# A change to a kernel

A Trainium2 kernel in Tile. Each change is traced through the code before it is run; then its result is given, and at the end why.

## The inputs

From the reference program:

~~~python
D_MODEL = 1024
BATCH = 1
SEQ = 1024
DEPTH = 1
CHUNK = 64
LEFT_CHUNKS = 8
BAND = (LEFT_CHUNKS + 1) * CHUNK
Q_BLOCK = 128
MLA_HEADS = 8
MLA_Q_RANK = 256
MLA_KV_RANK = 128
MLA_NOPE = 64
MLA_ROPE = 32
MLA_QK = MLA_NOPE + MLA_ROPE
MLA_V = 64
ROPE_THETA = 10000.0
CA_HEADS = 8
CA_HEAD_DIM = 64
REL_CLIP = 128
D_MIX = MLA_HEADS * MLA_V + CA_HEADS * CA_HEAD_DIM
D_IN = MLA_Q_RANK + MLA_KV_RANK + MLA_ROPE + 3 * CA_HEADS * CA_HEAD_DIM
D_FF = 2816
CONV_WIDTH = 3
N_MOD = 6
EPS = 1e-6
NEG_INF = -1e30
kernel_name = "hybrid_mla_chunkband_convffn_adaln"
_drawn_inputs = setup_inputs
def setup_inputs(seed: int = 0) -> dict:
    key = jax.random.key(seed)
    ks = jax.random.split(key, 24)
    f32 = jnp.float32
    def nrm(k, shape, fan_in):
        return jax.random.normal(k, shape, f32) * (fan_in ** -0.5)
    def gain(k, shape):
        return 1.0 + 0.05 * jax.random.normal(k, shape, f32)
    L = DEPTH
    x = jax.random.normal(ks[0], (BATCH, SEQ, D_MODEL), f32)
    c = jax.random.normal(ks[1], (BATCH, D_MODEL), f32)
    offsets = jax.random.randint(ks[2], (BATCH, 1), 0, 4096, dtype=jnp.int32)
    positions = (offsets + jnp.arange(SEQ, dtype=jnp.int32)[None, :]).astype(jnp.int32)
    return {
        "x": x,
        "c": c,
        "positions": positions,
        "w_ada": nrm(ks[3], (L, D_MODEL, N_MOD * D_MODEL), D_MODEL),
        "b_ada": 0.02 * jax.random.normal(ks[4], (L, N_MOD * D_MODEL), f32),
        "g_attn_norm": gain(ks[5], (L, D_MODEL)),
        "w_in": nrm(ks[6], (L, D_MODEL, D_IN), D_MODEL),
        "g_q_latent": gain(ks[7], (L, MLA_Q_RANK)),
        "g_kv_latent": gain(ks[8], (L, MLA_KV_RANK)),
        "w_q_up": nrm(ks[9], (L, MLA_Q_RANK, MLA_HEADS * MLA_QK), MLA_Q_RANK),
        "w_kv_up": nrm(ks[10], (L, MLA_KV_RANK, MLA_HEADS * (MLA_NOPE + MLA_V)), MLA_KV_RANK),
        "g_mla_q": gain(ks[11], (L, MLA_QK)),
        "g_mla_k": gain(ks[12], (L, MLA_QK)),
        "g_ca_q": gain(ks[13], (L, CA_HEAD_DIM)),
        "g_ca_k": gain(ks[14], (L, CA_HEAD_DIM)),
        "rel_bias": 0.5 * jax.random.normal(ks[15], (L, CA_HEADS, 2 * REL_CLIP + 1), f32),
        "w_out": nrm(ks[16], (L, D_MIX, D_MODEL), D_MIX),
        "g_mlp_norm": gain(ks[17], (L, D_MODEL)),
        "w_up": nrm(ks[18], (L, D_MODEL, 2 * D_FF), D_MODEL),
        "conv_w": nrm(ks[19], (L, CONV_WIDTH, 2 * D_FF), CONV_WIDTH),
        "conv_b": 0.02 * jax.random.normal(ks[20], (L, 2 * D_FF), f32),
        "w_down": nrm(ks[21], (L, D_FF, D_MODEL), D_FF),
    }
def setup_inputs(seed=0):
    import zlib
    import numpy as np
    out = dict(_drawn_inputs(seed))
    spreads = {}
    factors = {'g_attn_norm': 8.0,
     'g_q_latent': 8.0,
     'g_kv_latent': 5.771,
     'g_mla_q': 8.0,
     'g_mla_k': 8.0,
     'g_ca_q': 8.0,
     'g_ca_k': 8.0,
     'conv_b': 18.254,
     'g_mlp_norm': 6.295}
    for name, (base, spread) in spreads.items():
        noise = np.random.default_rng([zlib.crc32(name.encode()), seed]).standard_normal(out[name].shape)
        drawn = base * np.exp(spread * noise) if base else spread * noise
        out[name] = __import__('jax').numpy.asarray(drawn.astype(out[name].dtype))
    for name, factor in factors.items():
        out[name] = (out[name] * factor).astype(out[name].dtype)
    return out
~~~

## The kernel

This version passes the check below. Parts that the changes do not touch are left out, as marked.

~~~python
import contextlib
import math
from contextlib import ExitStack
import numpy as np
import concourse.bacc as bacc
import concourse.bass as bass
import concourse.tile as tile
from concourse import mybir
from concourse.bass_utils import run_bass_kernel_spmd
from concourse.masks import make_identity
F32 = mybir.dt.float32
F32R = mybir.dt.float32r
F16 = mybir.dt.float16
BF16 = mybir.dt.bfloat16
I32 = mybir.dt.int32
AF = mybir.ActivationFunctionType
ALU = mybir.AluOpType
AX = mybir.AxisListType
PSUM = bass.MemoryType.PSUM
MUL, ADD, SUB, MIN, MAX = ALU.mult, ALU.add, ALU.subtract, ALU.min, ALU.max
P = 128
D = 1024
S = 1024
NT = S // P
ND = D // P
FF = 2816
NF = FF // P
EPS = 1e-6
BIG = 1e30
MASK = 2.0 ** 100
QR, KVR, ROPE, NOPE, VD = 256, 128, 32, 64, 64
QK = NOPE + ROPE
HD = 64
NM = QR + KVR + ROPE
GRP = 2
GSTEP, LAG = 2, 4
NPRE = 10
DEPTH = 3
OFF_S, OFF_P, OFF_V = 400, 200, 200
P_BUFS, HL_BUFS, TB = 3, 4, 1
MODE_C = "1111"
MODE_M = "1111"
PSCALE, VSCALE = 2.0 ** 15, 2.0 ** 14
R_CA, R_MLA = 1.9, 0.5
C_C, C_GA, C_GM, C_B, C_GQL, C_GKL = 0, 8, 16, 24, 72, 74
C_CAQ, C_CAK, C_MQ, C_MK = 75, 76, 77, 78
C_INV, C_RQ, C_RK = 79, 95, 127
C_RB = 159
C_CV = 167
NC_PACK = C_CV + 44 * 4
TWO_PI = 2.0 * math.pi
MAGIC = 12582912.0
def _grid(x, q):
    return round(x / q) * q
def layer_kernel(ctx, tc, I, out):
    nc = tc.nc
    pe, act, dve, pool, sp = nc.tensor, nc.scalar, nc.vector, nc.gpsimd, nc.sync
    def f32(ap):
        return ap.bitcast(F32)
    def scale_pool(o, i, s):
        pool.tensor_scalar(o, i, s, 1.0, op0=MUL, op1=MUL)
    def hi_of(eng, o, i):
        if eng == "a":
            act.activation(o, i, AF.Copy)
        elif eng == "p":
            pool.tensor_scalar(o, i, 1.0, 0.0, op0=MUL, op1=ADD)
        else:
            dve.tensor_copy(o, i)
    def lo_of(eng, o, i, hi):
        (pool if eng == "p" else dve).tensor_tensor(o, i, f32(hi), op=SUB)
    cst = ctx.enter_context(tc.tile_pool(name="cst", bufs=1))
    dram = ctx.enter_context(tc.tile_pool(name="dram", bufs=1, space=bass.MemoryType.DRAM))
    oT_d = dram.tile([ND, P, S], F32, name="oT_d")
    part_d = dram.tile([NT, P, D], F32, name="part_d")
    ga_d = dram.tile([P, D], F32, name="ga_d")
    x1_d = dram.tile([NT, P, D], F32, name="x1_d")
    g_d = dram.tile([7, NF // 2, P, 512], F32, name="g_d")
    pk = cst.tile([P, C_CV], F32, name="pk")
    sp.dma_start(pk[:], I["pack"][:, :C_CV])
    pos_i = cst.tile([P, NT], I32, name="pos_i")
    ident = cst.tile([P, P], F32, name="ident")
    make_identity(nc, ident)
    ones = cst.tile([P, P], F32, name="ones")
    pool.memset(ones[:], 1.0)
    nhalf = cst.tile([P, 1], F32, name="nhalf")
    pool.memset(nhalf[:], -0.5)
    modT = cst.tile([P, 4, ND], F32, name="modT")
    cs = cst.tile([P, ND], F32, name="cs")
    act.activation(cs[:], pk[:, C_C:C_C + ND], AF.Silu)
    gk_ca = cst.tile([P, 1], F32, name="gk_ca")
    dve.scalar_tensor_tensor(gk_ca[:], pk[:, C_CAQ:C_CAQ + 1], -(HD ** -0.5),
                             pk[:, C_CAK:C_CAK + 1], op0=MUL, op1=MUL)
    gk_m = cst.tile([P, 1], F32, name="gk_m")
# ... lines 94 to 96 left out
    anchor = {}
    def rsqrt_mean(r, ss, n, cols=None):
        sc = ss if cols is None else ss[:, cols]
        pool.tensor_scalar(sc, sc, 1.0 / n, EPS, op0=MUL, op1=ADD)
        anchor["r"] = pool.tensor_tensor(r, ss, nhalf[:].to_broadcast(list(r.shape)), op=ALU.pow).ins
    right = tc.tile_pool(name="hw", bufs=1, side="right")
    hw = right.__enter__()
    att_pg = tc.tile_pool(name="apg", bufs=1, side="left")
    apg = att_pg.__enter__()
    tabq = apg.tile([P, NT, 64], F32, name="tabq")
    tabk = apg.tile([P, NT, 64], F32, name="tabk")
    kr = apg.tile([P, NT, ROPE], F32, name="kr")
    ssr = cst.tile([P, NT], F32, name="ssr")
    psA = tc.tile_pool(name="psA", bufs=1, space=PSUM)
    ps = psA.__enter__()
    startp = tc.tile_pool(name="start", bufs=1, side="left")
    st = startp.__enter__()
    def rtile(name, shape=(P, 512), dt=F32):
        return apg.tile(list(shape), dt, name=name, tag="R", bufs=4)
    def qtile(name):
        return apg.tile([P, 512], F32, name=name, tag="sq", bufs=2)
    def atile(name):
        return apg.tile([P, 512], F32, name=name, tag="A", bufs=4)
    def pgtile(shape, dt, name):
        return apg.tile(shape, dt, name=name, tag="pg", bufs=6)
    def gemm3(pt, pairs, start=True, stop=True):
        n = len(pairs)
        for i, (sh, sl, mh, ml) in enumerate(pairs):
            pe.matmul(pt, sh, mh, start=(start and i == 0), stop=False)
            pe.matmul(pt, sh, ml, start=False, stop=False)
            last = pe.matmul(pt, sl, mh, start=False, stop=(stop and i == n - 1))
        anchor["pe"] = last.ins
    trail = []
    def gemm3_f(pt, pairs, step=GSTEP):
        n, w = len(pairs), pt.shape[-1]
        for i0 in range(0, n, step):
            part = pairs[i0:i0 + step]
            if len(trail) > LAG:
                with tc.issue_after(trail[-1 - LAG]):
                    gemm3(pt, part, i0 == 0, i0 + step >= n)
            else:
                gemm3(pt, part, i0 == 0, i0 + step >= n)
            yield 3 * len(part) * max(107, w / 2.4 + 2.5)
    def load_w(*a, **k):
        tiles = []
        for _ in load_steps(tiles, *a, **k):
            pass
        return tiles
    def load_steps(tiles, name, src, ncol, he="a", ssw=None):
        for k in range(ND):
            if ncol <= 256:
                w = hw.tile([P, 2, 256], F32R, name=f"{name}s{k}", tag="ws", bufs=16)
                hi, lo = w[:, 0, :ncol], w[:, 1, :ncol]
            else:
                wh = hw.tile([P, 512], F32R, name=f"{name}h{k}", tag="ws", bufs=16)
                wl = hw.tile([P, 512], F32R, name=f"{name}l{k}", tag="ws", bufs=16)
                hi, lo = wh[:, :ncol], wl[:, :ncol]
            for c0 in range(0, ncol, 256):
                c = slice(c0, min(c0 + 256, ncol))
                raw = hw.tile([P, 256], F32, name=f"{name}r{k}_{c0}", tag="wr", bufs=3)
# ... lines 157 to 167 left out
    def load_ada(dd, c):
        w = st.tile([P, 2, 512], F32, name=f"adaw_{dd}_{c}", tag="wa", bufs=5)
        anchor["ada"] = sp.dma_start(w[:], I["w_ada_a"][dd][:, 2 * c:2 * c + 2]).ins
        wada[dd, c] = w
# ... lines 172 to 174 left out
    ssx = cst.tile([P, NT], F32, name="ssx")
    rx = cst.tile([P, NT], F32, name="rx")
    for t in range(NT):
        xt = pgtile([P, D], F32, f"x{t}") if t < 4 else st.tile([P, D], F32, name=f"x{t}", tag="x", bufs=4)
        sp.dma_start(xt[:], I["x"][t * P:(t + 1) * P, :])
        xs.append(xt)
    for t in range(NT):
        xt = xs[t]
        junk = st.tile([P, D], mybir.dt.bfloat16, name=f"xj{t}", tag="hv", bufs=2)
# ... lines 184 to 186 left out
    def mod_transpose(src, k, h, row, pspool, psum_tag, pb, hpool, tag, tmp, nbuf, veng, leng):
        pt = pspool.tile([P, 512], F32, name=f"ht_ps{row}_{k}_{h}", tag=psum_tag, bufs=pb)
        for j in range(4):
            pe.transpose(pt[:, j * P:(j + 1) * P], src(j), ident[:])
        pg = hpool.tile([P, 2, 512], F32R, name=f"hT{row}_{k}_{h}", tag=tag, bufs=nbuf)
        a, b = modT[:, row, k:k + 1], modT[:, row + 1, k:k + 1]
        anchor["act"] = act.activation(pg[:, 0], pt[:], AF.Identity, scale=a, bias=b).ins
        v = tmp.tile([P, 512], F32, name=f"hv{row}_{k}_{h}", tag="hv", bufs=2)
# ... lines 195 to 203 left out
    qk0 = [ps.tile([P, 1024], F32, name=f"qk0_{i}", tag="S", bufs=2) for i in range(2)]
    accs = {}
    ssw0 = cst.tile([P, ND], F32, name="ssw0")
    wv0, wv0r = [], []
    def wv0_load():
        with tc.issue_after(anchor["ada"]):
            for k in range(ND):
                r = st.tile([P, 256], F32, name=f"wv0_r{k}", tag="wvr", bufs=8)
                anchor["sp"] = sp.dma_start(r[:], I["w_v"][0][:, k, :]).ins
                wv0r.append(r)
    def wv0_split(k):
        w = hw.tile([P, 2, 256], F32R, name=f"wv0_s{k}", tag="ws", bufs=16)
        junk = st.tile([P, 512], F32, name=f"wv0_j{k}", tag="wvj", bufs=1)
        with tc.issue_after(anchor["lov"]), tc.issue_after(anchor["lop"]):
            hi_of("v", w[:, 0], wv0r[k][:])
            lo_of("p", w[:, 1], wv0r[k][:], w[:, 0])
            dve.tensor_tensor_reduce(junk[:, :256], wv0r[k][:], wv0r[k][:], 1.0, 0.0, MUL, ADD,
                                     accum_out=ssw0[:, k:k + 1])
        wv0.append((w[:, 0], w[:, 1]))
    def ada_pair(dd):
        acc = rtile(f"adacc_{dd}")
        for k in range(ND):
            w = wada[dd, k // 2][:, k % 2]
            if k == 0:
                dve.tensor_scalar(acc[:], w, cs[:, 0:1], None, op0=MUL)
            else:
                dve.scalar_tensor_tensor(acc[:], w, cs[:, k:k + 1], acc[:], op0=MUL, op1=ADD)
        accs[dd] = acc
    ada_pair(0)
    for d in range(ND):
# ... lines 234 to 240 left out
        pt = ps.tile([P, 512], F32, name=f"p_ada{d}", tag="mm", bufs=2)
        for i in range(2):
            c0 = half * 256 + i * P
            pe.matmul(pt[:, i:i + 1], accs[dd][:, c0:c0 + P], ones[:, 0:1], start=True, stop=True)
        tmp = cst.tile([P, 1], F32, name=f"adat{d}", tag="adat", bufs=2)
        dve.tensor_scalar(tmp[:], pt[:, 0:1], pk[:, C_B + 8 + d:C_B + 9 + d], 1.0, op0=ADD, op1=ADD)
# ... lines 247 to 260 left out
    att = tc.tile_pool(name="att", bufs=1, side="left", reuse_waits="tile")
    at = att.__enter__()
    vscale = {}
    def pow2_scale(nm, ssw, b2, n, fac):
        t = cst.tile([P, 3, ND], F32, name=f"vs{nm}")
        dve.tensor_tensor(t[:, 0, :n], ssw, b2, op=MUL)
        pt = ps.tile([P, 512], F32, name=f"vsp{nm}", tag="mm", bufs=2)
        pe.matmul(pt[:, :n], ones[:], t[:, 0, :n], start=True, stop=True)
        dve.tensor_reduce(t[:, 1, 0:1], pt[:, :n], axis=AX.X, op=ADD)
        dve.tensor_scalar(t[:, 1, 0:1], t[:, 1, 0:1], fac, 1e-30, op0=MUL, op1=ADD)
        pool.tensor_tensor(t[:, 1, 1:2], t[:, 1, 0:1], nhalf[:], op=ALU.pow)
        ab = cst.tile([P, 2], F32, name=f"vab{nm}")
# ... lines 273 to 279 left out
    hb = cst.tile([P, ND], F32, name="hb")
    dve.tensor_tensor(hb[:], modT[:, 1, :], modT[:, 1, :], op=MUL)
    hb2 = cst.tile([P, ND], F32, name="hb2")
    dve.tensor_tensor(hb2[:], modT[:, 0, :], modT[:, 0, :], op=MUL)
    dve.scalar_tensor_tensor(hb[:], hb[:], 1.0 / D, hb2[:], op0=MUL, op1=ADD)
    gb2 = cst.tile([P, 1], F32, name="gb2")
    dve.tensor_tensor(gb2[:], pk[:, C_GKL:C_GKL + 1], pk[:, C_GKL:C_GKL + 1], op=MUL)
    def qk_norm(src_psum, nm, qn, j0, eng=pool):
        raw = rtile(f"raw{nm}")
        act.activation(raw[:], src_psum, AF.Copy)
        sq = qtile(f"sq{nm}")
        anchor["act"] = act.activation(sq[:], raw[:], AF.Square).ins
        ss = cst.tile([P, 8], F32, name=f"ss{nm}", tag="ss", bufs=4)
        r = cst.tile([P, 8], F32, name=f"r{nm}", tag="rr", bufs=4)
        dve.tensor_reduce(ss[:], sq[:].rearrange("p (a b) -> p a b", a=8), axis=AX.X, op=ADD)
        rsqrt_mean(r[:], ss[:], HD)
        eng.tensor_tensor(qn[:, j0:j0 + 2, :].rearrange("p t (a b) -> p (t a) b", a=4),
                           raw[:].rearrange("p (a b) -> p a b", a=8),
                           r[:].unsqueeze(2).to_broadcast([P, 8, HD]), op=MUL)
    def proj2(pt, t0, w, ncol):
        for i in range(2):
            h, j = divmod(t0 + i, 4)
            sl = slice(j * P, (j + 1) * P)
            yield from gemm3_f(pt[:, i * ncol:(i + 1) * ncol],
                               [(hT[k, h][:, 0, sl], hT[k, h][:, 1, sl]) + w[k] for k in range(ND)])
    qns, vts = {}, {}
    ahead = {}
    def coming(key):
        if key not in ahead:
            tiles, ssw = [], None
            if key == "m":
                g = load_steps(tiles, "wm_", I["w_m"], NM)
            elif key[0] == "q":
                g = load_steps(tiles, f"wq{key[2]}_", I["w_qk"][int(key[2])], 256)
            else:
                ssw = cst.tile([P, ND], F32, name=f"ssw{key[1]}")
                g = load_steps(tiles, f"wv{key[1]}_", I["w_v"][int(key[1])], 256, ssw=ssw)
            ahead[key] = g, tiles, ssw
        return ahead[key]
    def one_ahead(key):
        g, tiles, _ = coming(key)
        if len(tiles) < (4 if key == "m" else ND):
            with tc.issue_after(anchor["act"]):
                next(g)
    def weights(key):
        g, tiles, ssw = coming(key)
        with tc.issue_after(anchor["act"]):
            for _ in g:
                pass
        return tiles, ssw
    def f_qk(p):
        with tc.issue_after(r_last):
            w, _ = weights(f"qk{p}")
        for h in range(2):
            qns[p, h] = pgtile([P, 4, 256], F32, f"qn{p}_{h}")
        for t in range(0, NT, 2):
            pt = ps.tile([P, 512], F32, name=f"ipq{p}_{t}", tag="mm", bufs=2)
            yield from proj2(pt, t, w, 256)
            qk_norm(pt[:], f"{p}_{t}", qns[p, t // 4], t % 4)
    def f_v(pp):
        w, ssw = weights(f"v{pp}") if pp else (wv0, ssw0)
        for t in range(0, NT, 2):
            h, j = divmod(t, 4)
            if t == 0:
                for i in range(2):
                    vts[2 * pp + i] = apg.tile([P, NT, 2, 2, 64], F16, name=f"v{2 * pp + i}", tag="v16", bufs=3)
            pt = ps.tile([P, 512], F32, name=f"ipv{pp}_{t}", tag="mm", bufs=2)
# ... lines 347 to 360 left out
    ex = cst.tile([P, 1], F32, name="ex")
    with tc.issue_after(anchor["act"]):
        act.activation(ex[:], nhalf[:], AF.Exp)
    def f_ada():
        steps = [(m, n, k) for m in (2, 3, 4) for n in range(2) for k in range(ND)]
        wt = {}
        def load(i):
            if i < len(steps):
                m, n, k = steps[i]
                wt[i] = atile(f"aw{m}_{n}_{k}")
                c0 = m * D + n * 512
                with tc.issue_after(anchor["sp"]):
                    sp.dma_start(wt[i][:], I["w_ada"][k * P:(k + 1) * P, c0:c0 + 512])
        for i in range(2):
# ... lines 375 to 377 left out
        for i, (m, n, k) in enumerate(steps):
            if k == 0:
                acc = atile(f"aacc{m}_{n}")
            load(i + 2)
            with tc.issue_after(anchor["dve"]):
                if k == 0:
                    dve.tensor_scalar(acc[:], wt[i][:], cs[:, 0:1], None, op0=MUL)
# ... lines 385 to 390 left out
            pt = ps.tile([P, 512], F32, name=f"p_ada{m}_{n}", tag="mm", bufs=2)
# ... lines 392 to 396 left out
            else:
                for j in range(4):
                    pe.matmul(pt[:, j:j + 1], acc[:, j * P:(j + 1) * P], ones[:, 0:1], start=True, stop=True)
                act.activation(modT[:, 3 if m == 3 else 2, 4 * n:4 * n + 4], pt[:, 0:4], AF.Copy)
            yield 0
# ... lines 402 to 405 left out
    def gate_bcast(pt, acc, c0, w, alloc):
        br = alloc(f"brow{c0}")
        sp.dma_start(br[0:1, :w], I["b_ada"][:, c0:c0 + w])
        dve.tensor_tensor(acc[0:1, :w], acc[0:1, :w], br[0:1, :w], op=ADD)
        pe.matmul(pt, ones[:], acc[:, :w], start=True, stop=True)
    latT, lat = {}, {}
    def rope_apply(o, x, tab, t, nh, tmp, eng=pool):
        a = tmp[:, 0:nh * 32].rearrange("p (a b) -> p a b", a=nh)
        b = tmp[:, nh * 32:2 * nh * 32].rearrange("p (a b) -> p a b", a=nh)
        ct = tab[:, t:t + 1, 0:32].to_broadcast([P, nh, 32])
        sn = tab[:, t:t + 1, 32:64].to_broadcast([P, nh, 32])
        eng.tensor_tensor(a, x, ct, op=MUL)
        eng.tensor_tensor(b, x, sn, op=MUL)
        eng.tensor_tensor(o[:, :, 0:16], a[:, :, 0:16], b[:, :, 16:32], op=SUB)
        eng.tensor_tensor(o[:, :, 16:32], a[:, :, 16:32], b[:, :, 0:16], op=ADD)
    def f_m():
# ... lines 422 to 424 left out
        for t in range(NT):
            h, j = divmod(t, 4)
            sl = slice(j * P, (j + 1) * P)
            pt = ps.tile([P, 512], F32, name=f"mp_{t}", tag="mm", bufs=2)
            yield from gemm3_f(pt[:, :NM], [(hT[k, h][:, 0, sl], hT[k, h][:, 1, sl]) + w[k] for k in range(ND)])
            raw = rtile(f"lat_{t}")
            act.activation(raw[:, :NM], pt[:, :NM], AF.Copy)
            sq = qtile(f"msq_{t}")
            ss = cst.tile([P, 2], F32, name=f"mss_{t}", tag="ss", bufs=4)
            r = cst.tile([P, 2], F32, name=f"mr_{t}", tag="rr", bufs=4)
# ... lines 435 to 443 left out
            if t == 5:
                up_raw(0, atile)
            if t == 3:
                yield from lat_pages(0)
    def lat_pages(h):
        for b in range(3):
            ptt = ps.tile([P, 512], F32, name=f"lt_ps{h}_{b}", tag="T", bufs=TB)
            for jj in range(4):
                pe.transpose(ptt[:, jj * P:(jj + 1) * P], lat[4 * h + jj][:, b * P:(b + 1) * P], ident[:])
            pg = pgtile([P, 2, 512], F32R, f"latT{h}_{b}")
            gain = pk[:, C_GQL + b:C_GQL + b + 1]
            act.activation(pg[:, 0], ptt[:], AF.Copy, scale=gain)
            dve.scalar_tensor_tensor(pg[:, 1], ptt[:], gain, f32(pg[:, 0]), op0=MUL, op1=SUB)
            latT[b, h] = pg
            yield 436
    def rope_tables():
        cnt = [0]
        buf = [pgtile([P, 8, NT, 16], F32, f"rt{i}") for i in range(2)]
        def T():
            n = cnt[0] % 10
            cnt[0] += 1
            return buf[n // 8][:, n % 8]
        keep = (buf[1][:, 6], buf[1][:, 7])
        def rnd(src, q, o=None):
            o = T() if o is None else o
            dve.tensor_scalar(o, src, q, MAGIC, op0=MUL, op1=ADD)
            dve.tensor_scalar(o, o, MAGIC, None, op0=SUB)
            return o
        def fma(n, c, b):
            o = T()
            dve.scalar_tensor_tensor(o, n, c, b, op0=MUL, op1=ADD)
            return o
# ... lines 476 to 478 left out
        def reduce(src):
            n = rnd(src, 1.0 / TWO_PI)
            yield
            r = fma(n, -p1, src)
            r = fma(n, -p2, r)
            yield
            return fma(n, -p3, r)
        pf = cst.tile([P, NT], F32, name="pf")
# ... lines 487 to 528 left out
    G = {}
    def g4(shape, dt, name):
        return G["4"].tile(shape, dt, name=name, tag="G4", bufs=8)
    def g3(shape, dt, name):
        return G["3"].tile(shape, dt, name=name, tag="G3", bufs=16)
    mq, mk, mv = {}, {}, {}
    upraw, wo_n0, oca_in = {}, [], {}
    def up_raw(gr, alloc):
        rs = [alloc(f"wqr{gr}_{k}") for k in range(2)] + [alloc(f"wkr{gr}")]
        for k in range(2):
            sp.dma_start(rs[k][:], I["w_qu"][gr][:, k, :])
        sp.dma_start(rs[2][:], I["w_kvu"][gr])
        upraw[gr] = rs
    def up_scale(gr):
        raw = upraw[gr][2]
        ssw = cst.tile([P, 1], F32, name=f"sswm{gr}")
        junk = qtile(f"wkj{gr}")
        act.activation(junk[:, 0:256].rearrange("p (a b) -> p a b", a=4),
                       raw[:].rearrange("p (a b) -> p a b", a=4)[:, :, NOPE:], AF.Square, accum_out=ssw[:])
        vscale["m", gr] = pow2_scale(f"m{gr}", ssw[:], gb2[:], 1, float(KVR))
    def f_up(gr):
        if gr == 0:
            right.__exit__(None, None, None)
            for i in "4v3":
                G["cm" + i] = tc.tile_pool(name="gp" + i, bufs=1, side="right", reuse_waits="tile")
# ... lines 554 to 561 left out
        raw = upraw[gr][2]
# ... lines 563 to 565 left out
        if gr == 0:
            up_scale(gr)
            second = lat_pages(1)
        sc = vscale["m", gr][0]
        for t in range(NT):
            h, j = divmod(t, 4)
            sl = slice(j * P, (j + 1) * P)
            if gr == 0 and t == NT - 3:
                up_raw(1, atile)
                up_scale(1)
            if gr == 1 and 2 <= t < 6:
# ... lines 577 to 580 left out
            if t % 2 == 0:
                mq[gr, t // 2] = g3([P, 2, 4, QK], F32, f"qn{gr}_{t}")
                mk[gr, t // 2] = g3([P, 2, 4, QK], F32, f"kn{gr}_{t}")
                mv[gr, t // 2] = G["v"].tile([P, 2, 4, 2, 64], F16, name=f"vt{gr}_{t}", tag="Gv", bufs=8)
            pt = ps.tile([P, 512], F32, name=f"qu{gr}_{t}", tag="mm", bufs=2)
            yield from gemm3_f(pt[:], [(latT[k, h][:, 0, sl], latT[k, h][:, 1, sl], wq[k][:, 0], wq[k][:, 1])
                                for k in range(2)])
            rq = rtile(f"uqr{gr}_{t}")
            act.activation(rq[:], pt[:], AF.Copy)
            rq4 = rq[:].rearrange("p (a b) -> p a b", a=4)
            sq = qtile(f"usq{gr}_{t}")
            act.activation(sq[:, :384].rearrange("p (a b) -> p a b", a=4), rq4[:, :, :QK], AF.Square)
            ss = cst.tile([P, 8], F32, name=f"uss{gr}_{t}", tag="ss", bufs=4)
            r = cst.tile([P, 8], F32, name=f"ur{gr}_{t}", tag="rr", bufs=4)
# ... lines 595 to 598 left out
            pt = ps.tile([P, 512], F32, name=f"ku{gr}_{t}", tag="mm", bufs=2)
            yield from gemm3_f(pt[:], [(latT[2, h][:, 0, sl], latT[2, h][:, 1, sl], wk[:, 0], wk[:, 1])])
            if gr == 0 and t < 3:
                yield next(second)
            p4 = pt[:].rearrange("p (a b) -> p a b", a=4)
            raw = rtile(f"kraw{gr}_{t}", (P, 516))
            r3 = raw[:, :256].rearrange("p (a b) -> p a b", a=4)
            act.activation(r3, p4[:, :, 0:NOPE], AF.Copy)
# ... lines 607 to 620 left out
    def load_wo(k0, n, he, le, nk=4):
        ws = []
        for k in range(k0, k0 + nk):
            raw = atile(f"wor{k}_{n}")
            sl = slice(n * 512, (n + 1) * 512)
            sp.dma_start(raw[:], I["w_out"][k * P:(k + 1) * P, sl])
            w = g4([P, 2, 512], F32R, f"wo{k}_{n}")
            hi_of(he, w[:, 0], raw[:])
            with tc.issue_after(anchor["hll"]) if le == "v" else contextlib.nullcontext():
                lo_of(le, w[:, 1], raw[:], w[:, 0])
            ws.append(w)
        return ws
    def oca_fetch(t):
        oca_in[t] = rtile(f"cl{t}", (P, 4, P), F32R)
        sp.dma_start(f32(oca_in[t][:]), oT_d[4:8, :, t * P:(t + 1) * P].rearrange("k p t -> p k t"))
    def oca_split(t):
        lo, hi = oca_in[t], rtile(f"ch{t}", (P, 4, P), F32R)
        hi_of("a", hi[:], f32(lo[:]))
        lo_of("p", lo[:], f32(lo[:]), hi[:])
        oca_in[t] = hi, lo
    def f_oca():
        ws = [wo_n0, load_wo(4, 1, "a", "p")]
        for t in range(NT):
# ... lines 644 to 648 left out
            for n in range(2):
                pt = ps.tile([P, 512], F32, name=f"oc{t}_{n}", tag="mm", bufs=2)
# ... lines 651 to 654 left out
    qfix = [[at.tile([P, 512], F32R, name=f"qp{g}{o}") for o in range(2)] for g in range(2)]
    kfix = [at.tile([P, 2, 512], F32R, name=f"kp{n}") for n in range(3)]
    MROW = slice(QK, QK + NT)
    def mask_rows(page, g, second, value):
        v = page[MROW].rearrange("p (t h c) -> p t h c", t=4, h=2)
        pool.memset(f32(v[:, :, 1 - second]), 0.0)
        pool.tensor_scalar(v[:, :, second], ident[MROW, QK + 4 * g:QK + 4 * g + 4].unsqueeze(2).to_broadcast([NT, 4, 64]),
                           value, 0.0, op0=MUL, op1=ADD)
    def page_psum(src, name, rows, tag="T"):
        pt = ps.tile([P, 512], F32, name=f"{name}_ps", tag=tag, bufs=TB)
        with tc.issue_after(first[0]):
            for j in range(4):
                pe.transpose(pt[:rows, j * P:(j + 1) * P], src(j), ident[:])
        return pt
    masked = set()
# ... lines 670 to 672 left out
        if (gain is None, slot) not in masked:
# ... lines 674 to 703 left out
    class Unit:
        def __init__(u, nm, base, rows, pages, vst, g, band, bias, odd, dst_d, vs):
            u.nm, u.base, u.rows, u.pages, u.vst, u.g = nm, base, rows, pages, vst, g
            u.band, u.bias, u.odd, u.dst_d, u.vs = band, bias, odd, dst_d, vs
            u.pt = {}
        def scores(u, i):
# ... lines 710 to 714 left out
            rsum = cst.tile([P, 1], F32, name=f"rs{nm}", tag="rsum", bufs=4)
            ri = cst.tile([P, 1], F32, name=f"ri{nm}", tag="ri", bufs=4)
            with tc.high_priority(offset=OFF_S):
                s = ps.tile([P, 1024], F32, name=f"s{nm}", tag="S", bufs=2)
# ... lines 719 to 725 left out
                if u.band:
                    qh, ql = qpg
                    for x, a in enumerate((qh[u.odd], ql[u.odd])):
                        for c, ko, w, kh in segs:
                            last = pe.matmul(s[:, c:c + w], a[:, q], kpgs[kh][:, u.odd, ko:ko + w],
                                             start=(x == 0), stop=(x == 1))
                else:
                    for a in range(2):
                        for c, ko, w, kh in segs:
                            for b in range(2 - a):
                                rr = slice(0, QK if a or b else QK + NT)
                                last = pe.matmul(s[:, c:c + w], qpg[a][rr, q], kpgs[kh][rr, b, ko:ko + w],
                                                 start=(a == 0 and b == 0), stop=(a == 1))
                trail.append(last.ins)
                sv = s[:, c0:c0 + n]
                m = cst.tile([P, 1], F32, name=f"m{nm}", tag="m", bufs=4)
                if u.band:
# ... lines 743 to 745 left out
                    if n > 256:
                        m0 = cst.tile([P, 1], F32, name=f"m0{nm}", tag="m0", bufs=4)
# ... lines 748 to 753 left out
                else:
                    anchor["dve"] = dve.tensor_reduce(m[:], sv, axis=AX.X, op=MIN).ins
                    if u is units[-1] and i == 7:
                        with tc.issue_after(anchor["dve"]):
                            for f in late:
                                f()
                short = n <= (640 if u.band else 512)
                pieces = [(0, n)] if short else [(0, 512), (512, n)]
                if n <= 640:
                    pr = at.tile([P, 640], F32, name=f"P{nm}", tag="P", bufs=P_BUFS)
# ... lines 764 to 766 left out
            with tc.high_priority(offset=OFF_P):
# ... lines 768 to 771 left out
                else:
                    rp, post = cst.tile([P, 1], F32, name=f"rp{nm}", tag="rp", bufs=4), PSCALE
                    act.activation(rp[:], ri[:], AF.Copy, scale=PSCALE)
                for x, (p0, p1) in enumerate(pieces):
                    w = p1 - p0
                    cnt[0] += 1
                    if not u.band and cnt[0] % 4 == 0:
                        hl = apg.tile([P, 1024], F16, name=f"hl{nm}_{x}", tag="v16", bufs=3)
                    else:
                        hl = at.tile([P, 1280], F16, name=f"hl{nm}_{x}", tag="HL", bufs=HL_BUFS)
# ... lines 782 to 799 left out
                    if i % 2 == 0:
                        pair[0] += 1
                        if u.band or pair[0] % 2:
                            tt = at.tile([P, 20, P], F16, name=f"PT{nm}_{x}", tag="PT", bufs=2)
                        else:
                            tt = apg.tile([P, 16, P], F16, name=f"PT{nm}_{x}", tag="v16", bufs=3)
# ... lines 806 to 812 left out
                    else:
                        with tc.issue_after(anchor["om"]) if u is units[-1] and i == 7 else contextlib.nullcontext():
                            anchor["sp"] = turn().ins
                    for j in range(w // P):
                        where.setdefault(lo + p0 // P + j, []).append((b0 + j, b0 + j + w // P, i % 2))
            return sum(3 * max(107, w / 2.4) for _, _, w, _ in segs)
        def values(u, i):
            if i % 4 == 1:
                u.pv = ps.tile([P, 512], F32, name=f"pv{u.nm}_{u.g}", tag="pv", bufs=1)
# ... lines 822 to 835 left out
            with tc.high_priority(offset=OFF_V):
                for x, (_, j, c, w, mov) in enumerate(todo):
                    dst = u.pv[:, c:c + w]
                    if w > P:
                        dst = dst.rearrange("p (a b) -> p a b", a=2)
                    last = pe.matmul(dst, u.vst(j), mov, start=(x == 0), stop=(x == len(todo) - 1),
                                     skip_group_check=True)
                trail.append(last.ins)
                if i % 4 == 3:
                    final = u is units[-1]
                    dst = rtile(f"o{u.nm}_{u.g}") if final else \
                        at.tile([P, 512], F32, name=f"o{u.nm}_{u.g}", tag="o", bufs=1)
# ... lines 848 to 856 left out
    qlow = [at.tile([P, 512], F32R, name=f"qlow{n}") for n in range(3)]
# ... lines 858 to 862 left out
    held = []
    late = []
    biases = {}
    def load_bias(hd):
        b = apg.tile([P, 256], F32, name=f"bias{hd}", tag="bias", bufs=3)
        with tc.issue_after(anchor["sp"]):
            sp.dma_start(b[:], I["bias"][hd])
        biases[hd] = b
    def mask_bias(hd):
        b = biases[hd]
        dve.tensor_scalar(b[:], b[:], pk[:, C_RB + hd:C_RB + hd + 1], -1.0, op0=SUB, op1=MUL)
        dve.memset(b[0:64, 192:256], BIG)
    pages = {}
    def ca_unit(p, g, o):
        def prep():
            if (p, g, o) == (0, 0, 0):
                load_bias(0)
            if g == 0 and o == 0:
                load_bias(2 * p + 1)
            if g == 1 and o == 0 and p < 3:
                load_bias(2 * p + 2)
            if g == 0:
                mask_bias(2 * p + o)
            if o == 0:
                pages["c", p, g] = ca_pages(p, g)
# ... lines 888 to 897 left out
        def prep():
            q = qk_page(lambda j: mq[gr, (4 * g + j) // 2][:, j % 2, hh, :], f"mq{gr}{hh}_{g}", QK, g, g, None)
            k = qk_page(lambda j: mk[gr, (4 * g + j) // 2][:, j % 2, hh, :], f"mk{gr}{hh}_{g}", QK, g, 2 if g else hh % 2, gk_m[:QK])
            pages[gr, hh, g] = (q, k)
# ... lines 902 to 915 left out
    def fill_step():
        while fillers:
            key, gen = fillers[0]
            try:
                c = next(gen)
            except StopIteration:
                done.add(key)
# ... lines 923 to 928 left out
            if key == "qk1":
                if rope[0] is None:
                    rope[0] = rope_tables()
                with tc.issue_after(anchor["dve"]):
                    next(rope[0], None)
            if key not in ("v0", "up0", "up1", "oca"):
                nside[0] += c
                while nside[0] > 1700:
                    nside[0] -= 1700
                    next(side[0], None)
            return c
        return None
    def need(keys):
        for k in keys:
            while k not in done:
                fill_step()
                if not fillers:
                    break
    debt = [0.0]
    def pace(cost, ratio):
        debt[0] += cost * ratio
        while debt[0] > 0:
            c = fill_step()
            if c is None:
                debt[0] = 0.0
                return
            debt[0] -= c
    with tc.issue_after(anchor["pe"]):
        for _ in range(NPRE):
            fill_step()
    first = [anchor["pe"]]
    units = [ca_unit(p, g, o) for p in range(4) for g in range(2) for o in range(2)]
    units += [mla_unit(gr, hh, g) for gr in range(2) for hh in range(4) for g in range(2)]
    ready = []
    tiles = [(u, i) for u in units for i in range(4 * u.g, 4 * u.g + 4)]
# ... lines 964 to 987 left out
    mlp0 = tc.tile_pool(name="mlp0", bufs=1, side="right", reuse_waits="tile")
    mp = {"a": mlp0.__enter__()}
    MB = {"raw": 4, "w2": 2, "s": 7, "ws": 5, "c": 2, "u": 3}
    goo = tc.tile_pool(name="go", bufs=1, side="right", reuse_waits="tile")
    go = goo.__enter__()
    oh, ol, ox = {}, {}, {}
    def o_load(t):
        ol[t] = go.tile([P, 4, P], F32R, name=f"ol{t}", tag="ol", bufs=4)
        oh[t] = go.tile([P, 4, P], F32R, name=f"oh{t}", tag="oh", bufs=4)
        anchor["ol"] = sp.dma_start(f32(ol[t][:]), oT_d[0:4, :, t * P:(t + 1) * P].rearrange("k p t -> p k t")).ins
        hi_of("a", oh[t][:], f32(ol[t][:]))
        if t < 4:
            lo_of("p", ol[t][:], f32(ol[t][:]), oh[t][:])
        else:
            queue("pool", pool.tensor_tensor, ol[t][:], f32(ol[t][:]), f32(oh[t][:]), op=SUB)
    queued = {}
    def queue(eng, f, *a, **k):
        if eng in queued:
            with tc.issue_after(queued[eng]):
                r = f(*a, **k)
        else:
            r = f(*a, **k)
        queued[eng] = r.ins
    def dq_(f, *a, **k):
        queue("dve", f, *a, **k)
    for t in range(4):
        o_load(t)
    with tc.issue_after(anchor["ol"]):
        held[0]()
    att.__exit__(None, None, None)
    att_pg.__exit__(None, None, None)
    psA.__exit__(None, None, None)
    gbp = tc.tile_pool(name="gB", bufs=1, side="right", reuse_waits="tile")
    gb = gbp.__enter__()
    xpool = tc.tile_pool(name="xp", bufs=1, side="left", reuse_waits="tile")
    xp = xpool.__enter__()
    psB = tc.tile_pool(name="psB", bufs=1, space=PSUM, reuse_waits="tile")
    ps2 = psB.__enter__()
    gmbc = xp.tile([P, D], F32, name="gmbc")
    hpl = tc.tile_pool(name="h2p", bufs=1, side="left", reuse_waits="tile")
    h2p = hpl.__enter__()
    tbp = tc.tile_pool(name="tb", bufs=1, side="left", reuse_waits="tile")
    tb = tbp.__enter__()
    B, v0, hpools = {}, {}, {}
    def mod_T(k, h):
        pt = ps2.tile([P, 512], F32, name=f"ht_ps2_{k}_{h}", tag="hT", bufs=2)
        for j in range(4):
            anchor["tr"] = pe.transpose(pt[:, j * P:(j + 1) * P], xn2[4 * h + j][:, k * P:(k + 1) * P], ident[:]).ins
        v = tb.tile([P, 512], F32, name=f"hv2_{k}_{h}", tag="v", bufs=13)
        act.activation(v[:], pt[:], AF.Identity, scale=modT[:, 2, k:k + 1], bias=modT[:, 3, k:k + 1])
        return v
    def bpage(nm, k, v, le):
        pg = hpools[(nm, k)] if (nm, k) in hpools else h2p.tile([P, 2, 512], F32R, name=f"{nm}_{k}")
        hi_of("a", pg[:, 0], v[:])
        if le == "q":
            dq_(dve.tensor_tensor, pg[:, 1], v[:], f32(pg[:, 0]), op=SUB)
        else:
            lo_of(le, pg[:, 1], v[:], pg[:, 0])
        B[nm, k] = pg
    ss2 = cst.tile([P, NT], F32, name="ss2")
    r2 = cst.tile([P, NT], F32, name="r2")
    xn2 = {}
    cvp = xp.tile([P, NC_PACK - C_CV], F32, name="cvp")
    gabc = gb.tile([P, D], F32, name="gabc")
    def mt(tag, shape, name, dt=F32):
        return mp["a" if tag in ("raw", "w2", "ws") else "b"].tile(list(shape), dt, name=name, tag=tag, bufs=MB[tag])
    def split(src, nm, tag="ws", le="p"):
        w = mt(tag, [P, 2, 512], nm, F32R)
        hi_of("a", w[:, 0], src)
        if le == "d":
            dq_(dve.tensor_tensor, w[:, 1], src, f32(w[:, 0]), op=SUB)
        elif le == "q":
            queue("pool", pool.tensor_tensor, w[:, 1], src, f32(w[:, 0]), op=SUB)
        else:
            lo_of(le, w[:, 1], src, w[:, 0])
        return w
    def product(pt, w, b, add=False, ks=range(4), skip=False, late=False):
        skip = skip or add
        if late:
            for k in ks:
                for x in range(2):
                    pe.matmul(pt, w[:, 0, k * P:(k + 1) * P], B[b, k][:, x], start=(k == 0 and x == 0), stop=False)
            for k in ks:
                last = pe.matmul(pt, w[:, 1, k * P:(k + 1) * P], B[b, k][:, 0], start=False, stop=(k == 3))
            return last.ins
        for k in ks:
            sh, sl = w[:, 0, k * P:(k + 1) * P], w[:, 1, k * P:(k + 1) * P]
            pg = B[b, k]
            pe.matmul(pt, sh, pg[:, 0], start=(k == 0 and not add), stop=False, skip_group_check=skip)
            pe.matmul(pt, sh, pg[:, 1], start=False, stop=False, skip_group_check=skip)
            last = pe.matmul(pt, sl, pg[:, 0], start=False, stop=(k == 3), skip_group_check=skip)
        return last.ins
    def ff_raw(j):
        raw = []
        for i in range(2):
            r = mt("raw", [P, D], f"wu{i}_{j}")
            with tc.issue_after(anchor["wu"]):
                anchor["wu"] = sp.dma_start(r[:], I["w_up"][i * NF + j].rearrange("p k m -> p (k m)")).ins
            raw.append(r)
        return raw
    def ff_load(j):
        raw = ff_raw(j)
        tag = "w2" if j else "ws"
        return raw, split(raw[0][:, :512], f"wa{j}", tag), split(raw[0][:, 512:], f"wb{j}", tag)
# ... lines 1092 to 1104 left out
    op_ = {t: gb.tile([P, D], F32, name=f"pa{t}", tag="pa", bufs=4) for t in range(4)}
    def x_load(t):
        if t > 3:
            op_[t] = gb.tile([P, D], F32, name=f"pa{t}", tag="pa", bufs=4)
        with contextlib.nullcontext() if t == 0 else tc.issue_after(anchor["wu"]):
            sp.dma_start(op_[t][:], part_d[t])
        if t == 0:
            sp.dma_start(gabc[:], ga_d[:])
        if t not in ox:
            ox[t] = tb.tile([P, D], F32, name=f"x1_{t}", tag="x1", bufs=8)
        with tc.issue_after(anchor["ol"]):
            anchor["wu"] = sp.dma_start(ox[t][:], I["x"][t * P:(t + 1) * P, :]).ins
    sq = {}
    def norm(t):
        sq[t] = act.activation(op_[t][:], ox[t][:], AF.Square, accum_out=ss2[:, t:t + 1]).ins
        queue("pool", pool.tensor_scalar, ss2[:, t:t + 1], ss2[:, t:t + 1], 1.0 / D, EPS, op0=MUL, op1=ADD)
        queue("pool", pool.tensor_tensor, r2[:, t:t + 1], ss2[:, t:t + 1], nhalf[:], op=ALU.pow)
    def scale(t):
        xn2[t] = ox[t]
        dq_(dve.tensor_scalar, ox[t][:], ox[t][:], r2[:, t:t + 1], 1.0, op0=MUL, op1=MUL)
    def first_page(k):
        with tc.issue_after(sq[5 + k // 4 + k // 6]):
            v0[k] = mod_T(k, 0)
            bpage("b11" if k < 4 else "b21", k % 4, v0[k], "q")
    ox[7] = tb.tile([P, D], F32, name="x1_7", tag="x1", bufs=8)
    s3 = gb.tile([P, 512], F32, name="ws3_1")
    for t in range(3):
        x_load(t)
    for t in range(NT):
        pt = ps2.tile([P, 1024], F32, name=f"op{t}", tag="op", bufs=3)
        for n in range(2):
            if t == NT - 1:
                with tc.issue_after(anchor["pe"]):
                    first_page(2 * n)
                    first_page(2 * n + 1)
            with tc.issue_after(anchor["tr"]) if t == NT - 1 else contextlib.nullcontext():
                gemm3(pt[:, n * 512:(n + 1) * 512],
                      [(oh[t][:, k], ol[t][:, k], wo[n][k][:, 0], wo[n][k][:, 1]) for k in range(4)])
# ... lines 1143 to 1173 left out
    for k in (6, 7):
        first_page(k)
    with tc.issue_after(sq[7]):
        wa1 = split(a11, "wa1", "w2", le="d")
        wb1 = split(a12, "wb1", "w2", le="d")
# ... lines 1179 to 1183 left out
    bp2 = tc.tile_pool(name="bp2", bufs=1, side="right", reuse_waits="tile")
    bp2_ = bp2.__enter__()
    for nm in ("t3", "t2", "t1", "t4", "b22"):
        for k in range(4):
            al = g4 if nm in ("t3", "t2") else lambda sh, dt, n: bp2_.tile(sh, dt, name=n)
            hpools[nm, k] = al([P, 2, 512], F32R, f"{nm}_{k}")
    cps = [ps2.tile([P, 1024], F32, name=f"c0_{q}", tag="op", bufs=3) for q in "gv"]
# ... lines 1191 to 1194 left out
    for k in range(4):
        hpools["b12", k] = tb.tile([P, 2, 512], F32R, name=f"b12_{k}", tag="x1", bufs=8)
# ... lines 1197 to 1221 left out
    mlp = tc.tile_pool(name="mlp", bufs=1, side="right", reuse_waits="tile")
# ... lines 1223 to 1228 left out
    psC = tc.tile_pool(name="psC", bufs=1, space=PSUM, reuse_waits="tile")
    ps3 = psC.__enter__()
    def bank(tag, name, n=1):
        return ps3.tile([P, n * 512], F32, name=name, tag=tag, bufs=2 if tag == "p1" else 1)
    def gate_row():
        steps = [(k, h) for k in range(ND) for h in range(2)]
        def load(i):
            if i == len(steps):
                return None
            k, h = steps[i]
            w = mt("s", [P, 512], f"adaw5_{k}{h}")
            c = 5 * D + h * 512
            sp.dma_start(w[:], I["w_ada"][k * P:(k + 1) * P, c:c + 512])
            return w
# ... lines 1243 to 1258 left out
    def conv(c, ch):
        cv = 4 * ch
        u = u0[ch] if ch in u0 else mt("u", [P, S], f"u{ch}")
        act.activation(u[:], c, AF.Identity, scale=cvp[:, cv + 2:cv + 3], bias=cvp[:, cv + 3:cv + 4])
        dve.scalar_tensor_tensor(u[:, 1:], c[:, :S - 1], cvp[:, cv + 1:cv + 2], u[:, 1:], op0=MUL, op1=ADD)
        dve.scalar_tensor_tensor(u[:, 2:], c[:, :S - 2], cvp[:, cv:cv + 1], u[:, 2:], op0=MUL, op1=ADD)
        return u
    us = []
    NK = NF // 2
# ... lines 1268 to 1270 left out
    def sptile(nm):
        nsp[0] += 1
        if nsp[0] <= 8 or nsp[0] % 5:
            return E["p"].tile([P, 2, 2, 512], F32R, name=nm, tag="sp", bufs=4)
        return E["dl"].tile([P, 2, 2, 512], F32R, name=nm, tag="sq", bufs=1)
    def halves(src, nm):
        w = sptile(nm)
        hi_of("a", w[:, 0], src)
        if "dl" in E:
            tt(w[:, 1], src, f32(w[:, 0]), SUB)
        else:
            lo_of("v", w[:, 1], src, w[:, 0])
        return w
    def wsrc(i, q):
        kb, n = 2 * i + q // 2, q % 2
        return I["w_down"][kb * P:(kb + 1) * P, n * 512:(n + 1) * 512]
    def early():
        hpl.__exit__(None, None, None)
        E["cm"] = tc.tile_pool(name="de", bufs=1, side="left", reuse_waits="tile")
        E["p"] = E["cm"].__enter__()
        for i in range(4):
            r = mt("raw", [P, D], f"de{i}").rearrange("p (a b) -> p a b", a=2)
            sp.dma_start(r[:, 0], wsrc(i, 0))
            sp.dma_start(r[:, 1], g_d[A_G11, i])
            dq[i] = halves(r, f"dne{i}")
    def keep(kind, n, i, src):
        dst = g_d[kind:kind + n, i].rearrange("k p c -> p k c")
        sp.dma_start(dst, src.rearrange("p (k c) -> p k c", k=n))
# ... lines 1299 to 1318 left out
    def ff_tile(j, cur):
# ... lines 1320 to 1329 left out
        if j:
            with tc.issue_after(p3_last[0]):
                product(p1[:], wb, "b21", add=True)
            act.activation(c[:, 0], p1[:], AF.Copy)
# ... lines 1334 to 1375 left out
    dlp = tc.tile_pool(name="dl", bufs=1, side="left", reuse_waits="tile")
    E["dl"] = dl = dlp.__enter__()
    drp = tc.tile_pool(name="dr", bufs=1, side="right", reuse_waits="tile")
    dr = drp.__enter__()
    psD = tc.tile_pool(name="psD", bufs=1, space=PSUM, reuse_waits="tile")
    ps4 = psD.__enter__()
    R = [None] * 4 + [dr.tile([P, 5, 512], F32, name=f"dnr{i}") for i in range(4, NK)]
    R[3] = dr.tile([P, 5, 512], F32, name="dnr3")
    R[:3] = [dl.tile([P, 5, 512], F32, name=f"dnr{i}") for i in range(3)]
    tail = {}
    def inorder(eng, f, *a, **k):
        if eng in tail:
            with tc.issue_after(tail[eng]):
                r = f(*a, **k)
        else:
            r = f(*a, **k)
        tail[eng] = r.ins
# ... lines 1393 to 1395 left out
    def two(n, name):
        banks[n] = ps4.tile([P, 2, 512], F32, name=name, tag=n, bufs=1)
    for n in ("B0", "B1", "A0", "A1"):
        two(n, f"dn{n}_0")
    def load(o, i):
        inorder("sp", sp.dma_start, o, i)
    def wload(i, b, q):
        load(R[i][:, b], wsrc(i, q))
    def gload(i, kind):
        load(R[i][:, 4], g_d[kind, i])
    def mm3(bk, t, w, start, stop, add):
        pt = banks[f"{bk}{t // 2}"][:, t % 2]
        sh, sl = w[:, 0, 1, t * P:(t + 1) * P], w[:, 1, 1, t * P:(t + 1) * P]
        pe.matmul(pt, sh, w[:, 0, 0], start=start, stop=False, skip_group_check=add)
        pe.matmul(pt, sh, w[:, 1, 0], start=False, stop=False, skip_group_check=add)
        pe.matmul(pt, sl, w[:, 0, 0], start=False, stop=stop, skip_group_check=add)
# ... lines 1412 to 1416 left out
        held = []
# ... lines 1418 to 1442 left out
    def tt(o, a, b, op):
        inorder("dve", dve.tensor_tensor, o, a, b, op=op)
    def quad(nm):
        return dl.tile([P, 4, 512], F32, name=nm, tag=nm, bufs=1)
    def pair(nm):
        return dl.tile([P, 2, 512], F32, name=nm, tag="o", bufs=4)
    p1s, wq_, u2 = quad("p1s"), quad("w5"), quad("u2")
    def gm_of(n):
        return gmbc[:, n * 512:(n + 1) * 512].unsqueeze(1).to_broadcast([P, 2, 512])
    def ext(o, a, bk, x):
        return lambda: tt(o[:, 2 * x:2 * x + 2], a[:, 2 * x:2 * x + 2], banks[f"{bk}{x}"][:], ADD)
    def rows(t0, n, d):
        return d[t0:t0 + 2, :, n * 512:(n + 1) * 512].rearrange("t p c -> p t c")
    out_v = out.rearrange("(t p) c -> t p c", p=P)
    def finish_out(h, n, x, src, o, store=True):
        t0 = 4 * h + 2 * x
        xt = []
        def mul():
            xt.append(pair(f"xo{h}{n}{x}"))
            load(xt[0][:], rows(t0, n, x1_d))
            tt(o, src, gm_of(n), MUL)
        def add():
            tt(o, o, xt[0][:], ADD)
            if store:
                sp.dma_start(rows(t0, n, out_v), o)
        return [mul, add]
    def sl2(q, x):
        return q[:, 2 * x:2 * x + 2]
    def c11():
        r = []
        for x in range(2):
            o = pair(f"o11{x}")
            r.insert(x, lambda o=o, x=x: tt(o[:], sl2(p1s, x), banks[f"B{x}"][:], ADD))
            r += finish_out(0, 0, x, o[:], o[:])
        return r
    def after(q, a, bk, h, n):
        r = []
        for x in range(2):
            r.append(ext(q, a, bk, x))
        for x in range(2):
            r += finish_out(h, n, x, sl2(q, x), sl2(q, x))
        return r
    def copy_p1():
        for x in range(2):
            act.activation(sl2(p1s, x), banks[f"A{x}"][:], AF.Copy)
# ... lines 1488 to 1500 left out
    for t in range(4):
        o = dl.tile([P, 512], F32, name=f"oe{t}", tag="oe", bufs=3)
# ... lines 1503 to 1510 left out
def _inputs(a):
    f = lambda n: np.ascontiguousarray(a[n][0])
    def cols(v):
        return np.ascontiguousarray(v.reshape(-1, P).T)
    def pad(v):
        o = np.zeros((P, 1), v.dtype)
        o[:v.shape[0], 0] = v
        return o
    def rep(v):
        return np.broadcast_to(v[None, :], (P, v.shape[0]))
# ... lines 1521 to 1527 left out
    pack = np.concatenate([
        cols(a["c"][0]), cols(f("g_attn_norm")), cols(f("g_mlp_norm")), cols(f("b_ada")),
        cols(f("g_q_latent")), cols(f("g_kv_latent")),
        np.tile(f("g_ca_q"), 2)[:, None], np.tile(f("g_ca_k"), 2)[:, None],
# ... lines 1532 to 1556 left out
def build(arrays):
    nc = bacc.Bacc("TRN2", target_bir_lowering=False, num_devices=1, dynamic_dma_scratch_size=1024)
    I = {k: nc.dram_tensor(k, v.shape, mybir.dt.from_np(v.dtype), kind="ExternalInput").ap()
         for k, v in arrays.items()}
    out = nc.dram_tensor("out_0_dram", (S, D), F32, kind="ExternalOutput").ap()
    with tile.TileContext(nc, schedule_with_timeline_sim=True) as tc, ExitStack() as ctx:
        layer_kernel(ctx, tc, I, out)
    return nc
def kernel(x, c, positions, w_ada, b_ada, g_attn_norm, w_in, g_q_latent, g_kv_latent, w_q_up, w_kv_up,
           g_mla_q, g_mla_k, g_ca_q, g_ca_k, rel_bias, w_out, g_mlp_norm, w_up, conv_w, conv_b, w_down):
    arrays = _inputs({k: np.asarray(v) for k, v in locals().items()})
    nc = build(arrays)
    r = run_bass_kernel_spmd(nc, [arrays], core_ids=[0])
    return r.results[0]["out_0_dram"].reshape(1, S, D)
~~~

## The check

Each version is built for the chip and then run in the instruction-level simulator with its race detector on. The run must end, and the outputs must be finite and agree with the reference within bounds. A version can fail by a data race, a semaphore race, a deadlock, NaN or inf, wrong values, a read of memory that it has not written, or a refusal by the build. The simulator fills memory that was never written with NaN and refuses most reads of bytes that still belong to an earlier tile. Tile gives a tile its slot at its first write; tiles of one tag take their slots in the order in which the code first writes them, while other ready work may be reordered; a deadlock over slots is found when the kernel is built.

## Change 1, to the kernel above

~~~diff
--- before.py
+++ after.py
@@ -599,7 +599,9 @@
             pt = ps.tile([P, 512], F32, name=f"ku{gr}_{t}", tag="mm", bufs=2)
             yield from gemm3_f(pt[:], [(latT[2, h][:, 0, sl], latT[2, h][:, 1, sl], wk[:, 0], wk[:, 1])])
             if gr == 0 and t < 3:
-                yield next(second)
+                with tc.issue_after(anchor["pe"]):
+                    c = next(second)
+                yield c
             p4 = pt[:].rearrange("p (a b) -> p a b", a=4)
             raw = rtile(f"kraw{gr}_{t}", (P, 516))
             r3 = raw[:, :256].rearrange("p (a b) -> p a b", a=4)
~~~

### Trace

1. One hunk, in `f_up`. `yield next(second)` becomes `c = next(second)` inside `tc.issue_after(anchor["pe"])`, followed by `yield c` outside the block. It touches the instructions that `second = lat_pages(1)` traces, the anchor `anchor["pe"]` and the local name `c`. No tile, tag, shape or index changes.

2. Which instruction is the anchor? `gemm3` ends with `anchor["pe"] = last.ins`. `gemm3_f` for `ku{gr}_{t}` has one pair, so n = 1 and, with GSTEP = 2, a single trip at i0 = 0. That trip issues three matmuls into `ku0_t` and yields. While the generator is suspended, the printed `scores` and `values` record their last matmul with `trail.append(last.ins)` and do not set `anchor["pe"]`. `fill_step` may also advance `side[0]`, though not while its key is `up0`. The printed `f_ada` issues its matmuls with `pe.matmul` directly. On the printed lines the anchor is the last matmul of `ku0_t`. In any case it is a TensorE instruction traced before `next(second)` runs. Parts of `f_up`, `fill_step` and `f_ada` are left out and are not guessed at.

3. What does the block enclose? Running the guard `gr == 0 and t < 3`:
- t = 0 gives b = 0. `lt_ps1_0` (tag "T", bufs TB = 1) receives four transposes of `lat[4..7][:, 0:128]` into columns 0:128 up to 384:512. Then the ScalarE copy and the VectorE subtract write `latT1_0` (tag "pg", bufs 6), and 436 is yielded.
- t = 1 gives b = 1, source columns 128:256.
- t = 2 gives b = 2, source columns 256:384.
- t = 3 to 7 and all of gr = 1 skip the branch.

The loop has three trips and there are three calls, so StopIteration is never raised.

4. Which edges are new? `issue_after` adds an ordering edge only for instructions on the anchor's engine. That covers the four `pe.transpose` calls per trip, twelve in all. `act.activation(pg[:, 0], ptt[:], ...)` and `dve.scalar_tensor_tensor(pg[:, 1], ...)` get none. They still follow the transposes through their reads of `ptt`.

5. Does the context stay open across a yield? `lat_pages` suspends at `yield 436`, control returns to `c = next(second)`, the `with` closes, and only then does `yield c` run. No instruction of an attention unit is traced under the block.

6. Does `c` clash with anything? Assigning it makes it local to `f_up`. The printed lines of `f_up` read no `c`, and `fill_step` has its own. The value is still 436, so `debt[0] -= c` in `pace` subtracts the same amount and the trace order is unchanged.

7. Can the new edges close a dependency cycle? Each edge runs from an instruction traced earlier to one traced later. A cycle would need the `ku0_t` matmul to depend on `lt_ps1_t`. With `h, j = divmod(t, 4)`, t = 0, 1, 2 give h = 0, so those matmuls read `latT[2, 0]` and `wk`. `latT[2, 0]` comes from `lat_pages(0)` in `f_m` at t == 3. The pages `latT[b, 1]` are first read at t = 4 by `qu0_4` and `ku0_4`, after all three are traced. The dataflow points forward.

8. Can they close a cycle over slots?
- "mm", 2 slots: `ku0_t` needs a slot left by an earlier "mm" tile, for example, for t > 0, `ku0_{t-1}`. That tile's printed reader is the copy into `kraw`, which was traced before the anchor and needs an "R" slot held by earlier-traced work.
- "T", 1 slot: delaying `lt_ps1_b` delays the later `page_psum` tiles and the scores behind them. Those are traced after the anchor. The anchor waits only on slots whose earlier holders were released by earlier-traced readers.
- "pg", 6 slots: `latT1_b` waits for the same earlier holder as before.

A delayed transpose holds nothing that `ku0_t` needs, since it takes "T" only at its first write.

9. Is any ordering lost or any bank shared? No dependency is removed. The reads of `lat[4..7]` and the reuse of "T" remain tracked. `ku0_t` and `lt_ps1_b` are separate live PSUM tiles, in separate banks. The Trainium skill, "PSUM — Partial Sum Buffer", states that matmuls start and complete in program order, and that a first-in-group matmul clears written bits only in its own bank. The transposes therefore cannot disturb the `ku0_t` sum, which has already been issued in full.

10. The change only narrows the TensorE order to the order in which the code already traces it. Values, space and operands are identical. The riskiest new item is the wait of the "T" transposes behind `ku0_t`. It is closed by `h, j = divmod(t, 4)` under `t < 3`, which keeps those matmuls on `latT[2, 0]`. The remaining risk is a different schedule exposing a slot wait in lines that are left out. The version is expected to pass.

Verdict before the run: it passes the check (chance of passing: 93 in 100).

### Result

The version deadlocked.

~~~text
DeadlockException: Deadlock detected!
Tile uqr0_0_4584 (needed by I-4585, InstActivation from kernel.py::589) is waiting for a slot of tag 'R' of pool 'apg' (bufs=4); all of that tag's slots are held by lat_4_4242, lat_5_4340, lat_6_4422, lat_7_4505.
Tile qu0_1_4617 (needed by I-4618, InstMatmult from kernel.py::125) is waiting for a slot of tag 'mm' of pool 'psA' (bufs=2); all of that tag's slots are held by ku0_0_4593, qu0_0_4561.
Tile wo6_0_5181 (needed by I-5182, InstActivation from kernel.py::64) is waiting for a slot of tag 'G4' of pool 'gp4' (bufs=8); all of that tag's slots are held by wk0_4538, wk1_4915, wo4_0_5087, wo5_0_5144, wq0_0_4532, wq0_1_4535, wq1_0_4909, wq1_1_4912.
Tile wor5_1_5333 (needed by I-5334, InstDMACopy from kernel.py::628) is waiting for a slot of tag 'A' of pool 'apg' (bufs=4); all of that tag's slots are held by wkr1_4789, wor4_1_5328, wor6_0_5179, wor7_0_5219.
If the tiles on a line above must be live at the same time, raise bufs= for their tag or give some of them another tag.
  line 1570, in kernel: nc = build(arrays)
  line 1564, in build: with tile.TileContext(nc, schedule_with_timeline_sim=True) as tc, ExitStack() as ctx:
~~~

## Trying a fix

The R line is the fault: `uqr0_0` needs a slot, and `lat_4` to `lat_7` hold all four. Each page of `lat_pages(1)` transposes all four `lat` tiles, so none is released before `lt_ps1_2`, traced at t = 2. Until `uqr0_0` copies `qu0_0` out, `qu0_0` keeps an mm slot; with `ku0_0` holding the other, `qu0_1` cannot start, and `ku0_1` comes after it. `with tc.issue_after(anchor["pe"])` puts `lt_ps1_1` behind `ku0_1` and `lt_ps1_2` behind `ku0_2`, which closes the cycle. The G4 and A waits likely follow from it. A repair can keep pages 1 and 2 behind a matmul that needs no R slot. The last matmul of `ku0_0` serves; more R buffers would cost space.

~~~diff
--- before.py
+++ after.py
@@ -600,5 +600,7 @@
             yield from gemm3_f(pt[:], [(latT[2, h][:, 0, sl], latT[2, h][:, 1, sl], wk[:, 0], wk[:, 1])])
             if gr == 0 and t < 3:
-                with tc.issue_after(anchor["pe"]):
+                if t == 0:
+                    page_after = anchor["pe"]
+                with tc.issue_after(page_after):
                     c = next(second)
                 yield c
~~~

All twelve transposes now follow only `ku0_0`, whose tile already holds its mm slot in the failing run. Pages 1 and 2 no longer wait for `ku0_1` or `ku0_2`, so `lat_4` to `lat_7` can be released before `uqr0_0`. No buffer or byte is added. The remaining risk is a slot wait in left-out lines, through the single T slot or a changed schedule; it looks small, since the original also needed these pages before `uqr0_0`. Chance of passing: 88 in 100.

The patched version passed the check.

The pass bears out the cause: with pages 1 and 2 released from `ku0_1` and `ku0_2`, an order exists. The patch cures the fault for the check; it was not run on a chip. It gives up those two later waits and keeps all twelve transposes behind one matmul. That `page_after` is the last matmul of `ku0_0` rests on the printed writers of `anchor["pe"]`; the link to the G4 and A waits stays likely.

## Why change 1 failed

The deciding rule comes from the code and the message: a tile keeps its slot until its last use has run, so an edge that delays the last reader of a tile also delays any later tile that must wait for that slot. Before the change the twelve transposes had no edge to any `ku0_t`. Tile could run them ahead of the trace order, and that freed the slots in time.

On a chip. The build stops while the instructions are being ordered, so no program exists and nothing reaches a chip.

The trace in hindsight. Step 8 went wrong. It said the `kraw` copy "needs an "R" slot held by earlier-traced work" and never named the holders. They were allocated earlier, but their last readers are the delayed transposes. "A delayed transpose holds nothing that `ku0_t` needs" counted only its destination and ignored its four source tiles. "The anchor waits only on slots whose earlier holders were released by earlier-traced readers" fails for the same reason.

The printed code showed `rtile(f"lat_{t}")` with `bufs=4`, the read `lat[4 * h + jj]` on all three trips, and `rq = rtile(f"uqr{gr}_{t}")` traced before the first `next(second)`. That is a fifth "R" tile wanted while four are live. The line that stores each tile in `lat` is left out, though the names pointed to it.

Step 7 holds for data edges only. Step 10 treated narrowing to trace order as safe, but trace order is infeasible here, and the passing kernel relied on leaving it. The patched version leaves it too: all three pages must run before the `uqr0_0` copy, which is traced ahead of them, and pages 1 and 2 run ahead of `ku0_1` and `ku0_2`. The closing point of step 10, `divmod(t, 4)` under `t < 3`, does not touch the "R" slots.

To carry over. When `tc.issue_after` delays an instruction, list the tags of the tiles it reads as well as the one it writes, and name each slot's holder and last reader. Then check whether the anchor needs one of those slots, including through the earlier copies that free the PSUM slot its tile waits for.
